# A change to a kernel

A Trainium2 kernel in Tile. Each change is traced through the code before it is run; then its result is given, and at the end why.

## The inputs

From the reference program:

~~~python
D_MODEL = 1024
BATCH = 1
SEQ = 1024
DEPTH = 1
CHUNK = 64
P_DIM = 256
SB_HEAD_DIM = 64
SB_WIDTH = 3 * D_MODEL // 8
SB_HEADS = SB_WIDTH // SB_HEAD_DIM
SB_QBLOCK = 128
ML_HEADS = 4
ML_WIDTH = 3 * D_MODEL // 8
ML_HEAD_DIM = ML_WIDTH // ML_HEADS
CONV_K = 4
SGU_WIDTH = D_MODEL - SB_WIDTH - ML_WIDTH
SGU_GROUPS = 4
SGU_GROUP_DIM = SGU_WIDTH // SGU_GROUPS
SGU_BLOCK = 128
IN_SPLITS = (SB_WIDTH, SB_WIDTH, SB_WIDTH, ML_WIDTH, ML_WIDTH, ML_WIDTH, ML_WIDTH, ML_HEADS, ML_HEADS, SGU_WIDTH, SGU_WIDTH)
N_IN = 3 * SB_WIDTH + 4 * ML_WIDTH + 2 * ML_HEADS + 2 * SGU_WIDTH
N_GROUPS = 4
EXPERTS_PER_GROUP = 8
N_EXPERTS = N_GROUPS * EXPERTS_PER_GROUP
TOP_K = 2
D_EXPERT = D_MODEL // 4
MOE_BLOCK = 512
EPS = 1e-6
kernel_name = "hymba_style_sb_mlstm_gmlp_hmoe_ple"
F32 = jnp.float32
~~~

The reference program's inputs, by name, type and shape:

~~~text
x: float32 [1, 1024, 1024]
p: float32 [1, 1, 1024, 256]
norm1_g: float32 [1, 1024]
w_in: float32 [1, 1024, 3208]
conv_w: float32 [1, 4, 768]
conv_b: float32 [1, 768]
igate_b: float32 [1, 4]
fgate_b: float32 [1, 4]
mnorm_g: float32 [1, 384]
sb_out_g: float32 [1, 384]
sgu_ln_g: float32 [1, 256]
sgu_ln_b: float32 [1, 256]
sgu_w: float32 [1, 4, 128, 128]
sgu_b: float32 [1, 4, 128]
sgu_out_g: float32 [1, 256]
w_out: float32 [1, 1024, 1024]
norm2_g: float32 [1, 1024]
router_gw: float32 [1, 1024, 4]
router_gb: float32 [1, 4]
router_ew: float32 [1, 1024, 32]
router_eb: float32 [1, 32]
w_gate: float32 [1, 32, 1024, 256]
w_up: float32 [1, 32, 1024, 256]
w_down: float32 [1, 32, 256, 1024]
ple_norm_g: float32 [1, 1024]
ple_gate_w: float32 [1, 1024, 1024]
ple_proj_w: float32 [1, 256, 1024]
final_g: float32 [1024]
~~~

## The kernel

This version passes the check below. Parts that the changes do not touch are left out, as marked.

~~~python
import math
from contextlib import ExitStack
import concourse.bass as bass
import concourse.tile as tile
from concourse import mybir
from concourse.bass import ds
from concourse.masks import make_identity
from concourse._compat import with_exitstack
F32 = mybir.dt.float32
F16 = mybir.dt.float16
I32 = mybir.dt.int32
AF = mybir.ActivationFunctionType
OP = mybir.AluOpType
# ... lines 14 to 16 left out
P = 128
S = 1024
D = 1024
NT = S // P
KT = D // P
EPS = 1e-6
SW = 64.0
ISW = 1.0 / SW
# ... lines 25 to 27 left out
HM = 4
# ... lines 29 to 31 left out
NG = 4
# ... lines 33 to 35 left out
NE = 32
EPG = 8
DE = 256
CAP = 128
BIG = 1 << 20
# ... lines 41 to 81 stand in the diff
def hybrid_kernel(ctx, tc, x, p, norm1_g, w_in, conv_w, conv_b, igate_b, fgate_b, mnorm_g, sb_out_g,
                  sgu_ln_g, sgu_ln_b, sgu_w, sgu_b, sgu_out_g, w_out, norm2_g,
                  router_gw, router_gb, router_ew, router_eb, w_gate, w_up, w_down,
                  ple_norm_g, ple_gate_w, ple_proj_w, final_g, out, dbg=None, stop=99):
    nc = tc.nc
    dbg = dbg or {}
    def pool(c, name, bufs=1, side="left", space=None):
        kw = {"space": space} if space is not None else {"side": side, "reuse_waits": "tile"}
        return c.enter_context(tc.tile_pool(name=name, bufs=bufs, **kw))
    const = pool(ctx, "const")
    dram = pool(ctx, "dram", space=DRAM)
    ps = pool(ctx, "ps", 1, space=PSUM)
    small = pool(ctx, "small", 4)
    jk = const.tile([P, D], F16, name="jk")
    turn = {}
    def bank(which, name, dt=F32, n=512):
        i = turn.get(which, 0)
        turn[which] = i + 1
        b = which[i % len(which)]
        return ps.tile([P, n], dt, tag="b" + b, name=name)
# ... lines 102 to 104 left out
    def rows(src, n):
        return bass.AP(tensor=src.tensor, offset=src.offset, ap=[[0, P], [1, n]])
    def rsq(ms, n, cnt, name, tag):
        a = small.tile([P, n], F32, name=name + "a", tag=tag + "a")
        nc.vector.tensor_scalar(a, ms, 1.0 / cnt, EPS, op0=OP.mult, op1=OP.add)
        r = small.tile([P, n], F32, name=name + "r", tag=tag + "r")
        nc.gpsimd.tensor_tensor(r, a, nhalf[:, :n], op=OP.pow)
        return r
    def rnorm(src, n, name, tag):
        ms = small.tile([P, 1], F32, name=name, tag=tag + "m")
        nc.scalar.activation(jk[:, :n], src, AF.Square, accum_out=ms)
        return rsq(ms, 1, n, name, tag)
    def split(hi, lo, src, scale):
        nc.scalar.activation(hi, src, AF.Copy, scale=scale)
        nc.vector.scalar_tensor_tensor(lo, src, scale, hi, op0=OP.mult, op1=OP.subtract)
    def mm3(o, a, w, first, last):
        nc.tensor.matmul(o, a[0], w[0], start=first, stop=False)
        nc.tensor.matmul(o, a[0], w[1], start=False, stop=False)
        nc.tensor.matmul(o, a[1], w[0], start=False, stop=last)
    nc.scalar.preload_act_table_set("natural_log_exp_and_others")
    nhalf = const.tile([P, 8], F32, name="nhalf")
    nc.vector.memset(nhalf, -0.5)
    ident = const.tile([P, P], F32, name="ident")
    make_identity(nc, ident)
    identh = const.tile([P, P], F16, name="identh")
    nc.vector.tensor_copy(identh, ident)
    negm = const.tile([P, P], F16, name="negm")
# ... lines 132 to 138 stand in the diff
    tri = const.tile([P, P], F16, name="tri")
    nc.vector.memset(tri, 1.0)
    nc.gpsimd.affine_select(tri, tri, pattern=[[1, P]], compare_op=OP.is_gt, fill=0.0,
                            base=0, channel_multiplier=-1)
    ones = const.tile([P, P], F16, name="ones")
# ... lines 144 to 150 stand in the diff
    zqk = dram.tile([2 * WM, S], F32, name="zqk")
    zvb = dram.tile([S, HM * (DM + 1)], F32, name="zvb")
    zob = dram.tile([S, WM], F32, name="zob")
    zyc = dram.tile([S, WU], F32, name="zyc")
    mxd = dram.tile([NT * HM, P], F32, name="mxd")
    dcd = dram.tile([NT * HM, 1], F32, name="dcd")
    hn2s = dram.tile([S, 2 * D], F16, name="hn2s")
    h2s = dram.tile([S, D], F32, name="h2s")
    perm = dram.tile([S, 4], I32, name="perm")
    tab = dram.tile([S * NE, 4], I32, name="tab")
    ys = dram.tile([2 * S, D], F32, name="ys")
# ... lines 162 to 175 left out
        def tile(self, shape, dt, tag, name=None, bufs=None):
            offs = self.tags[tag]
            self.n[tag] += 1
            return view(offs[(self.n[tag] - 1) % len(offs)], shape, dt)
# ... lines 180 to 184 left out
    def awake(n, which="7"):
        pz = bank(which, f"awake{n}")
        for _ in range(n):
            nc.tensor.matmul(pz[:, :P], tri, ones, start=True, stop=True)
    def load_w(name, cols, tag="wst"):
# ... lines 190 to 192 left out
        parts = []
        def fetch():
            k0 = 2 * len(parts)
            if k0 == KT:
                return
            st = wp.tile([P, 2, NB], F32, tag)
# ... lines 199 to 204 left out
        for _ in wp.tags[tag]:
            fetch()
        return wh, wl, parts, fetch
    def split_w(W):
        def lo(h, l, st):
            nc.vector.scalar_tensor_tensor(l, st, SW, h, op0=OP.mult, op1=OP.subtract)
            W[3]()
        for n in range(KT // 2):
            if n:
                lo(*W[2][n - 1])
            h, l, st = W[2][n]
# ... lines 216 to 229 left out
    def projN(name, W, n, t, halves=True):
# ... lines 231 to 276 left out
    with ExitStack() as cx:
        xp = pool(cx, "xp", 3, "right")
        g1 = xp.tile([P, D], F32, name="g1", bufs=1)
        vrow = xp.tile([64, P], F32, name="vrow", bufs=1)
        nc.vector.memset(vrow, 0.0)
        xs, rs = {}, {}
        def load(t):
            xs[t] = xp.tile([P, D], F32, name=f"x{t}", tag="x")
            nc.sync.dma_start(xs[t], x[0, t * P:(t + 1) * P, :])
        def root(t):
            rs[t] = rnorm(xs[t], D, f"r1_{t}", "n1")
        def norm(t):
            nc.vector.scalar_tensor_tensor(xs[t], xs[t], rs[t], g1, op0=OP.mult, op1=OP.mult)
        def turned(t):
            sl = slice(t * P, t * P + P)
            pts = []
            for k0 in (0, 4):
                pt = bank("56", f"pt{t}{k0}")
                for k in range(4):
                    nc.tensor.transpose(pt[:, k * P:(k + 1) * P], xs[t][:, (k0 + k) * P:(k0 + k + 1) * P], ident)
                pts.append((k0, pt.rearrange("p (k t) -> p k t", t=P)))
            for k0, pt in pts:
                split(hTh[:, k0:k0 + 4, sl], hTl[:, k0:k0 + 4, sl], pt, 1.0)
        def values(t):
            *_, pz = projN(f"pv{t}", WV, WA, t)
            return pz
        def values_out(t, pz):
# ... lines 304 to 309 stand in the diff
        def others_turned():
            pv = bank("56", "pvec")
            nc.tensor.transpose(pv[:, :64], vrow, ident[:64, :64])
            nc.vector.tensor_copy(vec, pv[:, :64])
            pt = bank("56", "psw")
# ... lines 315 to 317 left out
        sw = xp.tile([P, NG, P], F32, name="sw", bufs=1)
        load(0)
        nc.scalar.dma_start(g1, rows(norm1_g, D))
        with tc.manual_schedule(engines=FOUR):
# ... lines 322 to 334 left out
            for t in range(NT):
# ... lines 336 to 338 left out
                if t + 1 < NT:
                    turned(t + 1)
                if t + 2 < NT:
                    norm(t + 2)
                values_out(t, pz)
                if t + 3 < NT:
                    load(t + 3)
                for _ in range(2 if t == 2 else t < 2):
                    next(sp)
                if 0 < t < 5:
                    for o, src in loads[2 * t - 2:2 * t]:
                        nc.gpsimd.dma_start(o, src)
                if t == 3:
                    nc.gpsimd.dma_start(sw, sgu_w[0].rearrange("g t s -> t g s"))
                    nc.vector.memset(sw[0:64, :, 64:128], 0.0)
                    for _ in sp:
                        pass
                if t == 6:
                    others_turned()
                if t % 4 == 3:
                    for mms, then in proj_qk(0, W0, QKS[0], t // 4):
                        *_, pz = mms
# ... lines 361 to 374 left out
    def sgu(i):
        u, vt = uv[:, i, 0], uv[:, i, 1].rearrange("p (g d) -> p g d", g=NG)
        st = u2.tile([P, NG, 6], F32, name=f"st{i}", tag="st")
# ... lines 378 to 433 left out
        nc.scalar.activation(zr, zr, AF.Exp, scale=-1.0)
# ... lines 435 to 474 left out
        nc.scalar.activation(sg, sg, AF.Exp, scale=-1.0)
# ... lines 476 to 483 left out
    def gate_rows():
        R = NT * HM
# ... lines 486 to 494 left out
        pt = bank("012", "grt")
# ... lines 496 to 510 left out
        pt = bank("012", "gre")
# ... lines 512 to 514 left out
        be = mi[:, HM + R:2 * R + HM]
# ... lines 516 to 520 left out
        pt = bank("012", "grm")
# ... lines 522 to 532 left out
        nc.scalar.activation(e3, m0, AF.Exp, scale=-1.0, bias=gb[:, 2:3])
        yield
        pt = bank("012", "grc")
# ... lines 536 to 540 left out
    def w_out_all():
        def fetch(k):
            st = wp.tile([P, D], F32, "wo")
            nc.sync.dma_start(st, w_out[0, k * P:(k + 1) * P, :])
            return st
# ... lines 546 to 551 left out
    class Step:
        def __init__(self, h, i):
            self.h, self.i, self.n = h, i, (i + 1) * P
        def scores(self):
# ... lines 556 to 559 left out
            for s0 in range(0, n, 512):
# ... lines 561 to 563 left out
                last = s0 + m == n
# ... lines 565 to 584 left out
        def turned(self):
            h, i = self.h, self.i
            self.t = []
            for s0 in range(0, i + 1, 4):
                m = min(4, i + 1 - s0)
                pt = bank("56", f"at{h}{i}{s0}")
                for b in range(m):
                    nc.tensor.transpose(pt[:, b * P:(b + 1) * P], self.zc[:, (s0 + b) * P:(s0 + b + 1) * P], ident)
                self.t.append((m, pt))
# ... lines 594 to 616 left out
        def norm(self):
            i = self.i
            r = rnorm(ya[:, i], WA, f"ra{i}", "na")
            yield
            nc.vector.scalar_tensor_tensor(ya[:, i], ya[:, i], r, gy[:, 0:WA], op0=OP.mult, op1=OP.mult)
            tap("y", lambda d: d[i * P:(i + 1) * P, 0:WA], ya[:, i])
    bc = lambda a, n: a.unsqueeze(2).to_broadcast([P, HM, n])
    v97 = lambda a: a[:, :HM * 97].rearrange("p (h d) -> p h d", d=97)
    class Rows:
        def __init__(self, c):
            self.c, self.sl, self.early, self.po = c, slice(c * P, c * P + P), c < 2, {}
        def tile(self, shape, tag, bufs=1):
            if self.early:
                return wp.tile(shape, F32, tag)
            return m3.tile(shape, F32, name=f"{tag}{self.c}", tag=tag, bufs=bufs)
        def bank(self, which, name):
            return bank("012" if self.early else which, name)
# ... lines 634 to 644 left out
        def load_y(self):
            self.yc = self.tile([P, WU], "ycl", 2)
            nc.sync.dma_start(self.yc, zyc[self.sl, :])
# ... lines 648 to 744 left out
        def out_mm(self, nh, j0=0, j1=KT):
# ... lines 746 to 769 left out
            self.hl = o2.tile([P, 2, D], F16, name=f"hl{t}", tag="hl")
# ... lines 771 to 777 left out
        def hidden(self):
            t = self.c
            self.hT = o2.tile([P, 2, KT, P], F16, name=f"h2T{t}", tag="h2T", bufs=1)
            for a in range(2):
                pt = bank("67", f"h2t{t}{a}", F16, 1024)
                for k in range(KT):
                    nc.tensor.transpose(pt[:, k * P:(k + 1) * P], self.hl[:, a, k * P:(k + 1) * P], identh)
                (nc.vector.tensor_copy if a and t < NT - 1 else nc.scalar.copy)(self.hT[:, a], pt.rearrange("p (k t) -> p k t", t=P))
# ... lines 786 to 844 left out
        def slots(self, which="4"):
# ... lines 846 to 858 left out
            slot = sm(NE, "slot")
# ... lines 860 to 866 left out
        def placed(self, which="4"):
            self.slots(which)
            self.send()
        def send(self):
# ... lines 871 to 874 left out
            for k in range(2):
                nc.gpsimd.tensor_copy(si[:, k:k + 1], sf[:, k:k + 1])
                s_ = nc.gpsimd.indirect_dma_start(
# ... lines 878 to 882 left out
    def projections():
# ... lines 884 to 891 left out
        W = load_w(*jobs[0][:2])
        for _ in split_w(W):
# ... lines 894 to 909 left out
        for n, job in enumerate(jobs):
# ... lines 911 to 915 left out
            W = nxt
    KMAP = (0, 1, 2, 6, 3, 4, 5, 7)
    T = [Rows(c) for c in range(NT)]
    with tc.manual_schedule(engines=FOUR):
# ... lines 920 to 922 left out
        done = 0
# ... lines 924 to 984 left out
    lo = pool(cO, "lo", 1, "right")
# ... lines 986 to 1005 left out
    def clear(a):
        nc.sync.dma_start(ys.rearrange("(a q) (b n) -> a q b n", q=P, b=2)[a], zero.unsqueeze(1).to_broadcast([P, 2, 512]))
    wi = lo.tile([P, 4], F32, name="wi")
    nc.gpsimd.iota(wi, pattern=[[-1, 4]], base=4, channel_multiplier=0, allow_small_or_imprecise_dtypes=True)
    ei = lo.tile([P, NE], F32, name="ei")
    nc.gpsimd.iota(ei, pattern=[[1, NE]], base=0, channel_multiplier=0, allow_small_or_imprecise_dtypes=True)
    vals = const.tile([P, NT, 2, 4], I32, name="vals")
# ... lines 1013 to 1020 stand in the diff
    seen = lo.tile([P, 2], F32, name="seen")
    nc.vector.memset(seen, 0.0)
    tok = lo.tile([P, NT], F16, name="tok")
    nc.gpsimd.iota(tok, pattern=[[P, NT]], base=0, channel_multiplier=1, allow_small_or_imprecise_dtypes=True)
    head = const.tile([P, 2], I32, name="head")
    Macc = const.tile([P, NE], F16, name="Macc")
# ... lines 1027 to 1029 left out
    ysc = []
    class Expert:
        def __init__(self, e, w, g, wx=None, tb=None, xg=None):
            self.e, self.w, self.g, self.wx, self.tb, self.xg = e, w, g, wx, tb, xg
            self.st, self.slot, self.xT = [None] * 3, [None] * 3, None
            self.ids = head[:, e:e + 1] if e in (0, 1) else None
        def fetch(self, slot, a, q=nc.sync):
            self.slot[a] = slot
# ... lines 1038 to 1044 stand in the diff
                self.gw = [self.g.tile([P, KT, 2 * DE], F16, name=f"g{p_}{self.e}", tag=f"g{p_}") for p_ in "hl"]
            cs = slice(a * DE, (a + 1) * DE)
            ks = slice(0, KT) if half is None else slice(half * 4, half * 4 + 4)
# ... lines 1048 to 1056 stand in the diff
                self.dw = [self.wx.tile([P, 2, D], F16, name=f"d{p_}{self.e}", tag=f"d{p_}", bufs=NDW) for p_ in "hl"]
            split(self.dw[0], self.dw[1], self.st[2], SW)
            self.free(2)
        def gather(self):
            if self.ids is None:
                self.ids = self.tb[:, 0:1]
            nc.gpsimd.indirect_dma_start(
                out=self.xg.rearrange("p a k n -> p (a k n)"), out_offset=None, in_=hn2s,
                in_offset=bass.IndirectOffsetOnAxis(ap=self.ids, axis=0),
                bounds_check=S - 1, oob_is_err=False)
        def room(self):
            return self.wx.tile([P, 2, KT, P], F16, name=f"xT{self.e}", tag="xT", bufs=1)
        def turned(self):
            self.xT = self.xT or self.room()
            for a in range(2):
                pt = bank("01", f"xt{self.e}{a}", F16, 1024)
                for k in range(KT):
                    nc.tensor.transpose(pt[:, k * P:(k + 1) * P], self.xg[:, a, k], identh)
                (nc.vector.tensor_copy if a else nc.scalar.copy)(self.xT[:, a], pt.rearrange("p (k t) -> p k t", t=P))
        def up(self, a=None):
            if not a:
                self.pg = bank("23", f"pg{self.e}")
            cs = slice(0, 2 * DE) if a is None else slice(a * DE, a * DE + DE)
            for k in range(KT):
# ... lines 1081 to 1095 stand in the diff
            for nh in range(2):
                ns = slice(nh * 512, nh * 512 + 512)
                pd = bank("56", f"pd{self.e}{nh}")
                for k in range(2):
                    mm3(pd, (self.hT[:, 0, k], self.hT[:, 1, k]), (self.dw[0][:, k, ns], self.dw[1][:, k, ns]),
                        k == 0, k == 1)
                self.pd.append(pd)
        def scaled(self):
            self.yo = self.wx.tile([P, D], F32, name=f"yo{self.e}", tag="yo", bufs=1 if self.e == "o" else NYO)
            for nh, pd in enumerate(self.pd):
                nc.scalar.activation(self.yo[:, nh * 512:nh * 512 + 512], pd, AF.Copy, scale=self.tb.bitcast(F32)[:, 2:3])
        def scatter(self):
            s_ = nc.gpsimd.indirect_dma_start(
                out=ys, out_offset=bass.IndirectOffsetOnAxis(ap=self.tb[:, 1:2], axis=0),
                in_=self.yo, in_offset=None, bounds_check=2 * S - 1, oob_is_err=False)
            if self.e != "o":
                for o in ysc:
# ... lines 1113 to 1127 stand in the diff
        def __init__(self):
# ... lines 1129 to 1150 stand in the diff
            e, a = parts.pop(0)
            E[e].fetch(ready.pop(0), a, q)
    feed(len(ready))
    def at_(c, f, *a):
        if 0 <= c < NT:
            getattr(T[c], f)(*a)
    with tc.manual_schedule(engines=FOUR):
        T[0].turned()
# ... lines 1159 to 1214 left out
        T[n].hidden()
# ... lines 1216 to 1219 left out
        T[n].slots("0")
        last = bank("2", "last")[:, 0:2]
        T[n].count(last)
        nc.vector.tensor_tensor(head, seen, last, op=OP.add)
# ... lines 1224 to 1230 stand in the diff
            spare.append(pool(ctx, "ws4").tile([P, 2 * D], F32, name="ws4"))
        ws2 = pool(ctx, "ws2", 1, "right")
# ... lines 1233 to 1247 stand in the diff
            for t in range(NT):
                nc.tensor.matmul(pcn[:, NE:], ones, LE[:, t], start=(t == 0), stop=(t == NT - 1))
            nc.vector.tensor_copy(cnt[:, 0], pcn[0:1, :NE])
            nc.vector.scalar_tensor_tensor(cnt[:, 1], pcn[0:1, NE:], float(-S), cnt[:, 1], op0=OP.mult, op1=OP.add)
            nc.vector.tensor_reduce(mxc, cnt, axis=AX.XY, op=OP.max)
            nc.vector.tensor_copy(mxi, mxc)
            nc.vector.tensor_copy(cnti, cnt[:, 0])
            nc.vector.tensor_copy(done[:, 1:], pcn[:, NE:])
            nc.gpsimd.dma_start(tabs, tab[0:P * NE].rearrange("(q e) c -> q e c", e=NE))
# ... lines 1257 to 1269 stand in the diff
            T[t].weights()
            T[t].send()
        counts()
    def at_e(e, f, *a):
        if 0 <= e < NE:
            getattr(E[e], f)(*a)
# ... lines 1276 to 1283 stand in the diff
            with tc.For_i(0, NE) as e:
                with tc.For_i(0, S // CAP) as b:
                    n_e = nc.values_load(cnti[:, ds(e, 1)], min_val=0, max_val=S)
                    n_b = nc.values_load(least[:, ds(b, 1)], min_val=0, max_val=S)
# ... lines 1288 to 1298 stand in the diff
    def refill(e):
        while retired[0] < KEEP(e) and ready:
            retired[0] += 1
            kept.append(ready.pop(0))
        feed(min(len(ready), len(parts)))
    retired = [0]
# ... lines 1305 to 1311 stand in the diff
        nc.vector.tensor_tensor(R.own[:, :, 1:], LE[:, :, 1:], LE[:, :, :-1], op=OP.subtract)
        nc.gpsimd.memset(R.acc[:, 0], 0.0)
        for t in range(1, NT):
            nc.gpsimd.tensor_tensor(R.acc[:, t], R.acc[:, t - 1], R.own[:, t - 1], op=OP.add)
    def ranked():
        pk = bank("7", "rank")[:, :NT * NE]
        nc.tensor.matmul(pk, tri, R.own.rearrange("p t e -> p (t e)"), start=True, stop=False)
        nc.tensor.matmul(pk, ones, R.acc.rearrange("p t e -> p (t e)"), start=False, stop=True)
        w = R.s[:, D:D + NT * NE].rearrange("p (t e) -> p t e", e=NE)
        nc.vector.tensor_tensor(w, pk.rearrange("p (t e) -> p t e", e=NE),
                                done[:, :NE].unsqueeze(1).to_broadcast([P, NT, NE]), op=OP.add)
        nc.vector.tensor_tensor(w, w, R.own, op=OP.mult)
# ... lines 1324 to 1478 stand in the diff
        'ple_norm_g', 'ple_gate_w', 'ple_proj_w', 'final_g']
_OUTS = [((1, 1024, 1024), 'float32')]
def kernel(**inputs):
# ... lines 1482 to 1488 left out
    for name in _INS:
        a = _np.ascontiguousarray(inputs[name])
        arrays[f"in_{name}_dram"] = a
        args.append(nc.dram_tensor(f"in_{name}_dram", a.shape, _mybir.dt.from_np(a.dtype), kind="ExternalInput").ap())
    for i, (shape, dtype) in enumerate(_OUTS):
        dt = _mybir.dt.from_np(_np.dtype(dtype))
        args.append(nc.dram_tensor(f"out_{i}_dram", shape, dt, kind="ExternalOutput").ap())
# ... lines 1496 to 1500 left out
~~~

## The check

Each version is built for the chip and then run in the instruction-level simulator with its race detector on. The run must end, and the outputs must be finite and agree with the reference within bounds. A version can fail by a data race, a semaphore race, a deadlock, NaN or inf, wrong values, a read of memory that it has not written, or a refusal by the build. The simulator fills memory that was never written with NaN and refuses most reads of bytes that still belong to an earlier tile. Tile gives a tile its slot at its first write; tiles of one tag take their slots in the order in which the code first writes them, while other ready work may be reordered; a deadlock over slots is found when the kernel is built.

## Change 1, to the kernel above

~~~diff
--- before.py
+++ after.py
@@ -41,41 +41,40 @@
 ZCLAMP = 40.0
 NB = WM + 8
 DEBUG=0
-NWS2 = 4
+NWS2 = 5
 NWS3 = 4
-EARLY = 7
+EARLY = 8
 NX = 3
-SEQ = 31
+HS = 16.0
+CUT = 320
 NDW = 2
 NYO = 2
-GW = {7: (0, 1), 8: (2, 3), 9: (4,)}
+GW = {6: (0,), 7: (1,), 8: (2,), 9: (3,), 10: (4,)}
 GLAG = 1
-RANK = 4
+TAIL = 4
+RANK = 2
 SETS = (9, 30)
-TILES = ((11, 13), (14, 16), (17, 19), (21, 23), (25, 27))
-AFTER = (9, 12, 14, 19, 23, 28, 30)
+TILES = ((10, 13), (14, 17), (17, 20), (21, 24), (25, 28))
+AFTER = (8, 12, 14, 19, 23, 28, 30)
 from collections import defaultdict
 _p = defaultdict(list)
 def add(k, *ops): _p[k] += ops
 for t, (L, C) in enumerate(TILES):
     add((L, "turned"), ("load", t))
-    add((L + 1, "hidden"), ("add", t), ("embed", t))
-    add((L + 1, "gate"), ("norm", t))
+    add((L + 1, "late"), ("add", t))
+    add((L + 2, "mid"), ("rms", t))
+    add((L + 2, "late"), ("norm", t))
+    add((L + 2, "mid"), ("embed", t))
     add((C, "up"), ("turned", t))
     for i in range(2):
         add((C + i, "mm"), ("mm", t, i))
+        add((C + i, "emb"), ("emb", t, i))
         add((C + i, "gate"), ("gate", t, i), ("square", t, i))
-    add((C + 2, "up"), ("out", t))
+    add((C + 2, "mid"), ("out", t))
+    add((C + 2, "gate"), ("send", t))
 add((30, "turned"), ("load", 5))
-add((31, "up"), ("embed", 5), ("add", 5))
-add((31, "turned"), ("norm", 5), ("turned", 5), ("mm", 5, 0, "7", "23"))
-add((31, "hidden"), ("load", 6, 1), ("gate", 5, 0), ("square", 5, 0))
-add((NE, 0), ("mm", 5, 1, "4", "23"), ("load", 7, 0, 0), ("embed", 6), ("add", 6), ("norm", 6), ("gate", 5, 1), ("square", 5, 1))
-add((NE, 1), ("turned", 6), ("out", 5), ("mm", 6, 0, "7", "23"), ("embed", 7), ("add", 7), ("gate", 6, 0), ("square", 6, 0), ("norm", 7))
-add((NE, 2), ("mm", 6, 1, "4", "23"), ("turned", 7), ("gate", 6, 1), ("square", 6, 1))
-add((NE, 3), ("mm", 7, 0, "7", "23"), ("out", 6), ("gate", 7, 0), ("square", 7, 0), ("mm", 7, 1, "4", "23"), ("gate", 7, 1), ("square", 7, 1), ("out", 7))
 PLAN = dict(_p)
-KEEP = lambda e: min(8, max(0, e - 2))
+KEEP = lambda e: min(8, max(0, e - 4))
 HALVES = {3: (0,), 4: (1,), 5: (2,), 6: (3,), 7: (4, 5), 8: (6, 7)}
 FOUR = {mybir.EngineType.PE, mybir.EngineType.Activation, mybir.EngineType.DVE, mybir.EngineType.Pool}
 @with_exitstack
@@ -132,7 +131,9 @@
     nc.vector.memset(negm, 0.0)
     nc.gpsimd.affine_select(negm, negm, pattern=[[-1, P]], compare_op=OP.is_gt, fill=-60000.0,
                             base=0, channel_multiplier=1)
-    wmask = const.tile([P, P], F32, name="wmask")
+    wc = const.tile([P, 2 * P], F32, name="wc")
+    COLS = wc[:, P:].rearrange("p (n t h) -> p n t h", n=4, h=HM)
+    wmask = wc[:, :P]
     nc.vector.memset(wmask, 0.0)
     nc.gpsimd.affine_select(wmask, wmask, pattern=[[1, P]], compare_op=OP.is_ge, fill=-1e30,
                             base=0, channel_multiplier=-1)
@@ -144,7 +145,6 @@
     nc.vector.memset(ones, 1.0)
     one1 = const.tile([P, 1], F32, name="one1")
     nc.vector.memset(one1, 1.0)
-    COLS = const.tile([P, 4, NT, HM], F32, name="COLS")
     gv = const.tile([P, 2, 64], F32, name="gv")
     gates = gv[:, 0].rearrange("p (q t h) -> p q t h", q=2, h=HM)
     vec = gv[:, 1]
@@ -304,6 +304,7 @@
             split(V[:, t, :, 0, :], V[:, t, :, 1, :], pz[:, :WA].rearrange("p (h d) -> p h d", d=DA), ISW)
         loads = [(vrow[16:40], conv_w[0].rearrange("j (k c) -> (j k) c", c=P)),
                  (vrow[40:46], conv_b[0].rearrange("(k c) -> k c", c=P)), (vrow[46:50], sgu_b[0]),
+                 (vrow[50:58], ple_norm_g[0].rearrange("(k c) -> k c", c=P)),
                  (gy[:, 0:WA], rows(sb_out_g, WA)), (gy[:, WA:WA + WM], rows(mnorm_g, WM)),
                  (gy[:, WA + WM:], rows(sgu_out_g, WU)),
                  (lgb[:, 0], rows(sgu_ln_g, WU)), (lgb[:, 1], rows(sgu_ln_b, WU))]
@@ -1013,8 +1014,10 @@
     for k in range(2):
         nc.gpsimd.iota(vals[:, :, k, 0], pattern=[[P, NT]], base=0, channel_multiplier=1)
         nc.gpsimd.iota(vals[:, :, k, 1], pattern=[[2 * P, NT]], base=k, channel_multiplier=2)
-    nc.gpsimd.memset(vals[:, :, :, 3:4], 0)
     vf32 = vals.bitcast(F32)
+    nc.gpsimd.memset(vals[:, :, 1, 3:4], 0)
+    g3 = vf32[:, :, 0, 3]
+    nc.vector.tensor_scalar(g3, vec[:, 50:58], SW, None, op0=OP.mult)
     places = lo.tile([P, P], F16, name="places")
     nc.gpsimd.iota(places, pattern=[[1, P]], base=-S, channel_multiplier=0, allow_small_or_imprecise_dtypes=True)
     marked = lo.tile([P, 2, 2, P], F16, name="marked")
@@ -1038,7 +1041,7 @@
             self.st[a] = slot.rearrange("p (k n) -> p k n", k=KT if a < 2 else 2)
             q.dma_start(self.st[a], self.w[a].rearrange("(k q) n -> q k n", q=P))
         def free(self, a, now=True):
-            if now and self.e != "o":
+            if now:
                 ready.append(self.slot[a])
         def split_g(self, a, half=None):
             if a == 0 and not half:
@@ -1048,9 +1051,8 @@
             split(self.gw[0][:, ks, cs], self.gw[1][:, ks, cs], self.st[a][:, ks], SW)
             self.free(a, half != 0)
         def split_d(self):
-            if self.e == "o":
-                self.dw = [self.g.tile([P, KT, 2 * DE], F16, name=f"d{p_}o", tag=f"g{p_}").rearrange("p k n -> p (k n)")
-                           [:, :2 * D].rearrange("p (k n) -> p k n", k=2) for p_ in "hl"]
+            if hasattr(self, "dw"):
+                pass
             elif self.e == 0:
                 self.dw = [yaf[:, a * D:(a + 1) * D].bitcast(F16).rearrange("p (k n) -> p k n", k=2) for a in range(2)]
             else:
@@ -1081,15 +1083,14 @@
                 mm3(self.pg[:, cs], (self.xT[:, 0, k], self.xT[:, 1, k]), (self.gw[0][:, k, cs], self.gw[1][:, k, cs]),
                     k == 0, k == KT - 1)
         def act(self):
-            sg_ = self.wx.tile([P, DE], F32, name=f"sgl{self.e}", tag="sgl", bufs=1)
-            nc.scalar.activation(sg_, self.pg[:, :DE], AF.Silu, scale=ISW)
-            self.hm = self.wx.tile([P, DE], F32, name=f"hm{self.e}", tag="hm")
-            nc.vector.scalar_tensor_tensor(self.hm, self.pg[:, DE:], ISW, sg_, op0=OP.mult, op1=OP.mult)
+            self.hm = wc
+            nc.scalar.activation(wc, self.pg[:, :DE], AF.Silu, scale=ISW)
+            nc.vector.scalar_tensor_tensor(wc, self.pg[:, DE:], ISW, wc, op0=OP.mult, op1=OP.mult)
         def hidden(self):
-            ph = bank("4", f"ph{self.e}")
+            ph = bank("0", f"ph{self.e}")
             for k in range(2):
                 nc.tensor.transpose(ph[:, k * P:(k + 1) * P], self.hm[:, k * P:(k + 1) * P], ident)
-            self.hT = self.wx.tile([P, 2, 2, P], F16, name=f"hT{self.e}", tag="hT")
+            self.hT = self.wx.tile([P, 2, 2, P], F16, name=f"hT{self.e}", tag="hT", bufs=1)
             split(self.hT[:, 0], self.hT[:, 1], ph[:, :2 * P].rearrange("p (k t) -> p k t", t=P), 1.0)
         def down(self):
             self.pd = []
@@ -1113,15 +1114,31 @@
                     tc.declare_no_dep(s_.ins, o.ins, reason="distinct rows")
                 ysc.append(s_)
         def run(self):
+            def part(src, n):
+                st = self.wx.tile([P, D], F32, name="wst", tag="wst")
+                nc.sync.dma_start(st.rearrange("p (k n) -> p k n", n=n), src.rearrange("(k q) n -> q k n", q=P))
+                w = [self.wx.tile([P, D], F16, name=f"w{p_}o", tag=f"w{p_}") for p_ in "hl"]
+                split(w[0], w[1], st, SW)
+                return [v.rearrange("p (k n) -> p k n", n=n) for v in w]
+            self.gather()
+            self.turned()
+            self.pg = bank("23", "pgo")
             for a in range(2):
-                self.fetch(self.wx.tile([P, 2 * D], F32, name="wst", tag="wst"), a)
-                self.split_g(a)
-            self.gather()
-            for f in (self.turned, self.up, self.act, self.hidden):
-                f()
-            self.fetch(self.wx.tile([P, 2 * D], F32, name="wst", tag="wst"), 2)
-            for f in (self.split_d, self.down, self.scaled, self.scatter):
-                f()
+                o = self.pg[:, a * DE:(a + 1) * DE]
+                for k in range(KT):
+                    if k % 4 == 0:
+                        w = part(self.w[a][k * P:(k + 4) * P, :], DE)
+                    mm3(o, (self.xT[:, 0, k], self.xT[:, 1, k]), (w[0][:, k % 4], w[1][:, k % 4]), k == 0, k == KT - 1)
+            self.act()
+            self.hidden()
+            self.pd = [bank("56", f"pdo{nh}") for nh in range(2)]
+            for k in range(2):
+                w = part(self.w[2][k * P:(k + 1) * P, :], D)
+                for nh in range(2):
+                    ns = slice(nh * 512, nh * 512 + 512)
+                    mm3(self.pd[nh], (self.hT[:, 0, k], self.hT[:, 1, k]), (w[0][:, 0, ns], w[1][:, 0, ns]), k == 0, k == 1)
+            self.scaled()
+            self.scatter()
     E = [Expert(e, (w_gate[0, e], w_up[0, e], w_down[0, e]), gpool) for e in range(NE)]
     yaf = ya.rearrange("p t n -> p (t n)")
     class GateW:
@@ -1129,22 +1146,23 @@
             self.st, self.slot = [None] * 5, [None] * 5
         def fetch(self, slot, a, q=nc.sync):
             self.slot[a] = slot
-            k = KT if a < 4 else 2
-            src = ple_gate_w[0][:, a * DE:(a + 1) * DE] if a < 4 else ple_proj_w[0]
-            self.st[a] = slot.rearrange("p (k n) -> p k n", k=k)
+            src = ple_gate_w[0][a * 2 * P:(a + 1) * 2 * P] if a < 4 else ple_proj_w[0]
+            self.st[a] = slot.rearrange("p (k n) -> p k n", k=2)
             q.dma_start(self.st[a], src.rearrange("(k q) n -> q k n", q=P))
         def split(self, a, hi, lo):
-            split(hi, lo, self.st[a], SW)
+            if a < 4:
+                for k in range(2):
+                    split(hi[:, k], lo[:, k], self.st[a][:, k], g3[:, 2 * a + k:2 * a + k + 1])
+            else:
+                split(hi, lo, self.st[a], SW)
             ready.append(self.slot[a])
     E.append(GateW())
     parts = [(0, 0), (0, 1), (1, 0), (1, 1), (0, 2)]
     for e in range(NE):
-        if e + 2 <= SEQ:
+        if e + 2 < NE:
             parts += [(e + 2, 0), (e + 2, 1)]
         if e:
             parts += [(e, 2)]
-        if SEQ <= e < NE - 1:
-            parts += [(e + 1, 0), (e + 1, 1)]
         parts += [(NE, a) for a in GW.get(e, ())]
     def feed(n, q=nc.sync):
         for _ in range(n):
@@ -1224,7 +1242,7 @@
         cO.close()
         cM.close()
         cR.close()
-        fg, g3 = yaf[:, 0:D], yaf[:, D:2 * D]
+        fg = yaf[:, 0:D]
         ws3 = pool(ctx, "ws3")
         kept, spare = [], [ws3.tile([P, 2 * D], F32, name=f"ws3{i}") for i in range(3)]
         if NWS3 > 3:
@@ -1233,15 +1251,11 @@
         xgp = pool(ctx, "xgp", 1, "right")
         tabs = xgp.tile([P, NE, 4], I32, name="tabs")
         cnt = xgp.tile([1, 2, NE], F32, name="cnt")
-        mxi = xgp.tile([1, 1], I32, name="mxi")
+        most = xgp.tile([1, 2], I32, name="most")
+        mxi, mxc = most[:, 0:1], most.bitcast(F32)[:, 1:2]
         cnti = xgp.tile([1, NE], I32, name="cnti")
-        mxc = xgp.tile([1, 1], F32, name="mxc")
         done = xgp.tile([P, NE + 1], F32, name="done")
         order = xgp.tile([P, NT, 4], I32, name="order")
-        nc.gpsimd.memset(cnt, 0.0)
-        nc.gpsimd.memset(done[:, 0:1], 0.0)
-        for t in range(NT - 1):
-            nc.gpsimd.memset(cnt[:, 1, AFTER[t]:AFTER[t] + 1], float(S * P * (t + 1)))
         def counts():
             pcn = bank("2", "pcn")[:, :2 * NE]
             nc.tensor.matmul(pcn[:, :NE], ones, Macc, start=True, stop=True)
@@ -1257,13 +1271,17 @@
         xgs = [xgp.tile([P, 2, KT, P], F16, name=f"xg{i}") for i in range(NX - 1)]
         xgs.append(yaf[:, 2 * D:].bitcast(F16).rearrange("p (a k n) -> p a k n", a=2, k=KT))
         assert NX == 3
-        spare[3:3] = [ws2.tile([P, 2 * D], F32, name=f"ws2{i}") for i in range(NWS2)]
+        spare[3:3] = [ws2.tile([P, 2 * D], F32, name=f"ws2{i}") for i in range(NWS2)][::-1]
         ready[0:0] = spare[:EARLY]
         feed(EARLY)
         for e in range(2):
             E[e].xg = xgs[e]
         E[0].gather()
         E[1].gather()
+        nc.gpsimd.memset(cnt, 0.0)
+        nc.gpsimd.memset(done[:, 0:1], 0.0)
+        for t in range(NT - 1):
+            nc.gpsimd.memset(cnt[:, 1, AFTER[t]:AFTER[t] + 1], float(S * P * (t + 1)))
         ready[0:0] = spare[EARLY:]
         feed(len(spare) - EARLY, nc.gpsimd)
         for t in (n - 2, n - 1, n):
@@ -1276,8 +1294,11 @@
     over = nc.values_load(mxi, min_val=0, max_val=S * S)
     with tc.If(over > CAP):
         with tc.tile_pool(name="ovc", bufs=1, side="right") as ovc:
+            xo = ovc.tile([P, 2, KT, P], F16, name="xTo")
             late = ovc.tile([1, 1], F32, name="late")
             nc.vector.tensor_reduce(late, cnt[:, 1], axis=AX.X, op=OP.max)
+            lateh = ovc.tile([1, 1], F16, name="lateh")
+            nc.vector.tensor_scalar(lateh, late, 0.0, 2.0 * S, op0=OP.is_gt, op1=OP.mult)
             least = ovc.tile([1, S // CAP], I32, name="least")
             nc.gpsimd.iota(least, pattern=[[CAP, S // CAP]], base=0, channel_multiplier=0)
             nc.vector.tensor_scalar(least[:, 0:1], late, 0.0, float(S), op0=OP.is_le, op1=OP.mult)
@@ -1288,11 +1309,16 @@
                     with tc.If(n_e > n_b):
                         sq = lambda w: w[0, ds(e, 1)].rearrange("o k n -> (o k) n")
                         more = Expert("o", (sq(w_gate), sq(w_up), sq(w_down)), ovc, ovc, None, xgs[-1])
-                        more.xT = more.room()
+                        more.xT = xo
                         more.tb = ovc.tile([P, 4], I32, name="tbo")
                         nc.gpsimd.dma_start(more.tb, tab.rearrange("(b q e) c -> b q e c", q=CAP, e=NE)
                                             [ds(b, 1), :, ds(e, 1), :].rearrange("b q e c -> q (b e c)"))
                         more.run()
+            pl = bank("4", "late")[:, :1]
+            nc.tensor.matmul(pl, ones[0:1, :], lateh, start=True, stop=True)
+            gone = ovc.tile([P, 1], F32, name="gone")
+            nc.vector.tensor_copy(gone, pl)
+            nc.vector.tensor_scalar(tabs[:, :, 1], tabs[:, :, 1], gone, None, op0=OP.add)
     wx = pool(ctx, "wx", 2, "right")
     for e in range(NE):
         E[e].tb, E[e].xg, E[e].wx = tabs[:, e], xgs[e % NX], wx
@@ -1305,7 +1331,7 @@
     def slot():
         return (kept or ready).pop(0)
     def ranks():
-        R.s = slot()
+        R.s = yaf[:, :2 * D]
         f = R.s.bitcast(F16).rearrange("p (a t e) -> p a t e", a=8, e=NE)
         R.own, R.acc = f[:, 0, :NT], f[:, 1, :NT]
         nc.vector.tensor_copy(R.own[:, :, 0:1], LE[:, :, 0:1])
@@ -1324,155 +1350,249 @@
         R.at = R.s[:, D + NT * NE:D + NT * NE + NT]
         nc.vector.tensor_reduce(R.at, w, axis=AX.X, op=OP.add)
         R.pos = R.s.bitcast(I32)[:, 3 * D // 2:3 * D // 2 + NT]
-    def reorder():
-        sent = []
-        for t in range(NT):
+    sent = []
+    def reorder(*ts):
+        for t in ts:
             nc.gpsimd.tensor_copy(R.pos[:, t:t + 1], R.at[:, t:t + 1])
             s_ = nc.gpsimd.indirect_dma_start(
                 out=perm, out_offset=bass.IndirectOffsetOnAxis(ap=R.pos[:, t:t + 1], axis=0), in_=vals[:, t, 0, :], in_offset=None)
             for o in sent:
                 tc.declare_no_dep(s_.ins, o.ins, reason="distinct rows")
             sent.append(s_)
-        kept.append(R.s)
-        nc.gpsimd.dma_start(order, perm.rearrange("(t q) c -> q t c", q=P))
     class R:
         pass
     W = E[NE]
     def gate_w(a):
-        nh, n = a // 2, a % 2
-        if n == 0:
-            pg_.append([slot().bitcast(F16).rearrange("p (k n) -> p k n", k=KT) for _ in "hl"])
-        W.split(a, *(w[:, :, n * DE:(n + 1) * DE] for w in pg_[nh]))
+        if a % 2 == 0:
+            pg_.append([slot().bitcast(F16).rearrange("p (k n) -> p k n", k=4) for _ in "hl"])
+        W.split(a, *(w[:, a % 2 * 2:a % 2 * 2 + 2] for w in pg_[a // 2]))
     def proj_w():
         pw.append(slot().bitcast(F16).rearrange("p (a k n) -> p a k n", a=2, k=2))
         W.split(4, pw[0][:, 0], pw[0][:, 1])
     pg_, pw, sets = [], [], []
     def new_set():
         a, b, c = (slot() for _ in range(3))
-        sets.append(((a[:, :D], a[:, D:]), b, c[:, :D].bitcast(F16).rearrange("p (a k t) -> p a k t", a=2, k=KT), c[:, D:]))
+        sets.append(((a[:, :D], a[:, D:]), b, c[:, :D].bitcast(F16).rearrange("p (a k t) -> p a k t", a=2, k=KT),
+                     c[:, D:D + 512], c[:, D + 512:D + 768], c[:, D + 768:].bitcast(F16).rearrange("p (a k t) -> p a k t", a=2, k=2)))
     outs = []
     class Gate:
         def __init__(self, t):
-            self.t = t
+            self.pgs = {}
+            self.t, self.eng = t, nc.vector if t > NT - TAIL else nc.gpsimd
         def rows(self, out, src):
-            nc.gpsimd.indirect_dma_start(out=out, out_offset=None, in_=src,
+            return nc.gpsimd.indirect_dma_start(out=out, out_offset=None, in_=src,
                                          in_offset=bass.IndirectOffsetOnAxis(ap=order[:, self.t, 0:1], axis=0),
                                          bounds_check=S - 1, oob_is_err=False)
-        def load(self, s=0, n=None):
-            assert len(ysc) > (AFTER + (NE - 1,))[self.t]
-            h, self.y0, self.hT, self.gt = sets[s]
+        def load(self, *a):
+            self.load_h(*a)
+            self.load_y()
+        def load_h(self, s=0, n=None):
+            h, self.y0, self.hT, self.gt, self.pin, self.pT = sets[s]
             self.h3 = h[self.t % 2 if n is None else n]
-            self.pin = wx.tile([P, 2 * P], F32, name=f"pin{self.t}", tag="pin", bufs=1)
             self.rows(self.h3, h2s)
             self.rows(self.pin, p[0, 0])
-            self.rows(self.y0, ys.rearrange("(s k) n -> s (k n)", k=2))
+        def load_y(self):
+            assert len(ysc) > (AFTER + (NE - 1,))[self.t]
+            y_ = self.rows(self.y0, ys.rearrange("(s k) n -> s (k n)", k=2))
+            for e, s_ in enumerate(ysc):
+                if e > (AFTER + (NE,))[self.t]:
+                    tc.declare_no_dep(y_.ins, s_.ins, reason="rows of other tokens, or the same again")
+            seen_by.append((self.t, y_))
         def add(self):
             for a in range(2):
-                nc.vector.tensor_tensor(self.h3, self.h3, self.y0[:, a * D:(a + 1) * D], op=OP.add)
+                self.eng.tensor_tensor(self.h3, self.h3, self.y0[:, a * D:(a + 1) * D], op=OP.add)
+        def rms(self):
             ms = small.tile([P, 1], F32, name=f"ms{self.t}", tag="ms")
             nc.scalar.activation(jk, self.h3, AF.Square, accum_out=ms)
             self.r = rsq(ms, 1, D, f"rg{self.t}", "n3")
         def norm(self):
             self.hn = self.y0[:, :D]
-            nc.vector.scalar_tensor_tensor(self.hn, self.h3, self.r, g3, op0=OP.mult, op1=OP.mult)
-        def embed(self):
-            pt = bank("01", f"ptr{self.t}")[:, :2 * P]
+            self.eng.tensor_scalar(self.hn, self.h3, self.r, None, op0=OP.mult)
+        def embed(self, which="7"):
+            pt = bank(which, f"ptr{self.t}")[:, :2 * P]
             for k in range(2):
                 nc.tensor.transpose(pt[:, k * P:(k + 1) * P], self.pin[:, k * P:(k + 1) * P], ident)
-            self.pT = wx.tile([P, 2, 2, P], F16, name=f"pT{self.t}", tag="pT")
             split(self.pT[:, 0], self.pT[:, 1], pt.rearrange("p (k t) -> p k t", k=2), 1.0)
-        def turned(self):
+        def turned(self, which="74"):
             for k0 in range(0, KT, 4):
-                pt = bank("01", f"h3t{self.t}{k0}")
+                pt = bank(which[k0 // 4], f"h3t{self.t}{k0}")
                 for k in range(4):
                     nc.tensor.transpose(pt[:, k * P:(k + 1) * P], self.hn[:, (k0 + k) * P:(k0 + k + 1) * P], ident)
-                split(self.hT[:, 0, k0:k0 + 4], self.hT[:, 1, k0:k0 + 4], pt.rearrange("p (k t) -> p k t", t=P), 1.0)
-        def mm(self, nh, be="4", bg="7"):
+                split(self.hT[:, 0, k0:k0 + 4], self.hT[:, 1, k0:k0 + 4], pt.rearrange("p (k t) -> p k t", t=P), HS)
+        def mm(self, nh, which="7", cuts=(0, 512)):
+            for a, b in zip(cuts, cuts[1:]):
+                pg = bank(which, f"pgt{self.t}{nh}" + "b" * (a > 0))
+                for k in range(KT):
+                    mm3(pg[:, :b - a], (self.hT[:, 0, k], self.hT[:, 1, k]), [w[:, k % 4, nh * 512 + a:nh * 512 + b] for w in pg_[k // 4]],
+                        k == 0, k == KT - 1)
+                self.pgs[nh, a] = pg
+        def emb(self, nh, which="4"):
             ns = slice(nh * 512, nh * 512 + 512)
-            self.pd = bank(be, f"ppd{self.t}{nh}")
+            self.pd = bank(which, f"ppd{self.t}{nh}")
             for k in range(2):
                 mm3(self.pd, (self.pT[:, 0, k], self.pT[:, 1, k]), (pw[0][:, 0, k, ns], pw[0][:, 1, k, ns]), k == 0, k == 1)
-            self.pg = bank(bg, f"pgt{self.t}{nh}")
-            for k in range(KT):
-                mm3(self.pg, (self.hT[:, 0, k], self.hT[:, 1, k]), (pg_[nh][0][:, k], pg_[nh][1][:, k]), k == 0, k == KT - 1)
-        def gate(self, nh):
-            ns = slice(nh * 512, nh * 512 + 512)
-            nc.scalar.activation(self.gt[:, ns], self.pg, AF.Tanh, scale=0.5 * ISW)
-            nc.vector.scalar_tensor_tensor(self.gt[:, ns], self.gt[:, ns], 1.0, self.pd, op0=OP.add, op1=OP.mult)
-            nc.vector.scalar_tensor_tensor(self.h3[:, ns], self.gt[:, ns], 0.5 * ISW, self.h3[:, ns], op0=OP.mult, op1=OP.add)
-        def square(self, nh):
+        def gate(self, nh, a=0, b=512):
+            cs, ns = slice(a, b), slice(nh * 512 + a, nh * 512 + b)
+            nc.scalar.activation(self.gt[:, cs], self.pgs[nh, a][:, :b - a], AF.Tanh, scale=0.5 * ISW / HS)
+            nc.vector.scalar_tensor_tensor(self.gt[:, cs], self.gt[:, cs], 1.0, self.pd[:, cs], op0=OP.add, op1=OP.mult)
+            nc.vector.scalar_tensor_tensor(self.h3[:, ns], self.gt[:, cs], 0.5 * ISW, self.h3[:, ns], op0=OP.mult, op1=OP.add)
+        def square(self, nh, a=0, b=512):
             if nh == 0:
                 self.sq = small.tile([P, 2], F32, name=f"sq{self.t}", tag="sq")
-            nc.scalar.activation(jk[:, :512], self.h3[:, nh * 512:nh * 512 + 512], AF.Square,
-                                 accum_out=self.sq[:, nh:nh + 1])
+            nc.scalar.activation(jk[:, :b - a], self.h3[:, nh * 512 + a:nh * 512 + b], AF.Square, accum_out=self.sq[:, nh:nh + 1])
+        def summed(self):
+            self.ms = small.tile([P, 1], F32, name=f"ms{self.t}", tag="ms")
+            nc.vector.tensor_scalar(self.ms, self.sq[:, 0:1], 1.0 / D, EPS, op0=OP.mult, op1=OP.add)
+        def more(self):
+            nc.vector.scalar_tensor_tensor(self.ms, self.sq[:, 1:2], 1.0 / D, self.ms, op0=OP.mult, op1=OP.add)
+        def gained(self, a, b, eng=nc.vector):
+            eng.tensor_tensor(self.h3[:, a:b], self.h3[:, a:b], fg[:, a:b], op=OP.mult)
+        def last(self):
+            self.r = small.tile([P, 1], F32, name="rl", tag="n4r")
+            nc.gpsimd.tensor_tensor(self.r, self.ms, nhalf[:, :1], op=OP.pow)
+            nc.vector.tensor_scalar(self.h3[:, 384:], self.h3[:, 384:], self.r, None, op0=OP.mult)
+            nc.scalar.activation(self.h3[:, :384], self.h3[:, :384], AF.Copy, scale=self.r)
+            self.away()
         def out(self):
             nc.vector.tensor_tensor(self.sq[:, 0:1], self.sq[:, 0:1], self.sq[:, 1:2], op=OP.add)
-            r = rsq(self.sq[:, 0:1], 1, D, f"rf{self.t}", "n4")
-            nc.vector.scalar_tensor_tensor(self.h3, self.h3, r, fg, op0=OP.mult, op1=OP.mult)
+            self.r = rsq(self.sq[:, 0:1], 1, D, f"rf{self.t}", "n4")
+        def send(self):
+            if self.eng is nc.vector:
+                nc.vector.scalar_tensor_tensor(self.h3, self.h3, self.r, fg, op0=OP.mult, op1=OP.mult)
+            else:
+                self.eng.tensor_scalar(self.h3, self.h3, self.r, None, op0=OP.mult)
+                self.gained(0, D, self.eng)
+            self.away()
+        def away(self):
             s_ = nc.gpsimd.indirect_dma_start(
                 out=out[0], out_offset=bass.IndirectOffsetOnAxis(ap=order[:, self.t, 0:1], axis=0), in_=self.h3, in_offset=None)
             for o in outs:
                 tc.declare_no_dep(s_.ins, o.ins, reason="distinct rows")
             outs.append(s_)
+    seen_by = []
     G = [Gate(t) for t in range(NT)]
+    def scatter(e):
+        if e >= 0:
+            E[e].scatter()
+            for t, y_ in seen_by:
+                if e > (AFTER + (NE,))[t]:
+                    tc.declare_no_dep(ysc[-1].ins, y_.ins, reason="rows of other tokens, or the same again")
     def plan(e, point):
-        for f, t, *a in PLAN.get((e, point), ()):
+        for f, t, *a in PLAN.pop((e, point), ()):
             getattr(G[t], f)(*a)
     with tc.manual_schedule(engines=FOUR):
         nc.scalar.activation(jk[:, :1], vf32[:, n, 1, 2:3], AF.Silu)
         E[0].turned()
         E[2].gather()
         E[0].split_d()
-        for e in range(NE):
+        for e in range(NE - 1):
             refill(e)
-            if e <= SEQ:
-                at_e(e - 2, "scatter")
+            scatter(e - 2)
             at_e(e + NX, "gather")
             if e == RANK:
                 ranks()
-            if e == RANK + 1:
-                reorder()
+            if RANK < e <= RANK + 4:
+                reorder(2 * (e - RANK - 1), 2 * (e - RANK - 1) + 1)
+            if e == RANK + 6:
+                nc.gpsimd.dma_start(order, perm.rearrange("(t q) c -> q t c", q=P))
                 nc.gpsimd.dma_start(fg, rows(final_g, D))
-                nc.gpsimd.dma_start(g3, rows(ple_norm_g, D))
             E[e].up()
             plan(e, "up")
-            if e >= SEQ:
-                at_e(e - 1, "down")
-                E[e].split_d()
             E[e].act()
-            if e >= SEQ:
-                at_e(e - 1, "scaled")
-                at_e(e - 1, "scatter")
-            at_e(e + 1, "turned")
+            E[e + 1].turned()
+            if e == NE - 2:
+                E[e + 1].dw = [w.rearrange("p (k n) -> p k n", k=2) for w in slot().bitcast(F16).rearrange("p (a n) -> a p n", a=2)]
+                E[e + 1].split_d()
             plan(e, "turned")
-            E[e].hidden()
-            plan(e, "hidden")
+            plan(e, "mm")
+            at_e(e - 1, "down")
             if e == RANK:
                 ranked()
-            if e + 2 <= SEQ:
+            if e + 2 < NE:
                 E[e + 2].split_g(0)
+            plan(e, "mid")
+            if e + 2 < NE:
                 E[e + 2].split_g(1)
-            elif e < NE - 1:
-                E[e + 1].split_g(0)
-                E[e + 1].split_g(1)
-            if e < SEQ:
-                plan(e, "mm")
-                at_e(e - 1, "down")
-                if e:
-                    E[e].split_d()
-                for a in GW.get(e - GLAG, ()):
-                    gate_w(a) if a < 4 else proj_w()
-                if e in SETS:
-                    new_set()
-                plan(e, "gate")
-                at_e(e - 1, "scaled")
+            plan(e, "late")
+            E[e].hidden()
+            plan(e, "emb")
+            if e:
+                E[e].split_d()
+            for a in GW.get(e - GLAG, ()):
+                gate_w(a) if a < 4 else proj_w()
+            if e in SETS:
+                new_set()
+            at_e(e - 1, "scaled")
+            plan(e, "gate")
             plan(e, "end")
-        plan(NE, "pre")
-        E[NE - 1].down()
-        E[NE - 1].scaled()
-        E[NE - 1].scatter()
-        for n in range(20):
-            plan(NE, n)
+        a, z = NE - 2, NE - 1
+        scatter(a - 1)
+        G[6].load_h(1)
+        E[z].up()
+        E[z].act()
+        G[5].embed("7")
+        E[a].down()
+        E[a].scaled()
+        scatter(a)
+        G[5].add()
+        E[z].hidden()
+        G[5].rms()
+        G[5].norm()
+        G[7].load_h(0, 0)
+        E[z].down()
+        E[z].scaled()
+        G[6].load_y()
+        scatter(z)
+        G[5].turned("01")
+        G[7].load_y()
+        G[5].mm(0, "23")
+        G[5].emb(0, "7")
+        G[5].gate(0)
+        G[5].square(0)
+        G[6].embed("0")
+        G[6].add()
+        G[6].rms()
+        G[6].norm()
+        G[5].mm(1, "23")
+        G[5].emb(1, "4")
+        G[6].turned("01")
+        G[5].gate(1)
+        G[5].square(1)
+        G[6].mm(0, "23")
+        G[6].emb(0, "7")
+        G[5].out()
+        G[5].send()
+        G[6].gate(0)
+        G[6].square(0)
+        G[7].embed("0")
+        G[7].add()
+        G[7].rms()
+        G[7].norm()
+        G[6].mm(1, "23")
+        G[6].emb(1, "4")
+        G[7].turned("01")
+        G[6].gate(1)
+        G[6].square(1)
+        G[7].emb(0, "7")
+        G[7].mm(0, "23")
+        G[6].out()
+        G[6].send()
+        G[7].gate(0)
+        G[7].square(0)
+        G[7].emb(1, "4")
+        G[7].summed()
+        G[7].gained(0, 512)
+        G[7].mm(1, "23", (0, CUT, 512))
+        G[7].gate(1, 0, CUT)
+        G[7].square(1, 0, CUT)
+        G[7].more()
+        G[7].gained(512, 512 + CUT)
+        G[7].gate(1, CUT, 512)
+        G[7].square(1, CUT, 512)
+        G[7].gained(512 + CUT, D)
+        G[7].more()
+        G[7].last()
+    assert not PLAN, PLAN
 _INS = ['x', 'p', 'norm1_g', 'w_in', 'conv_w', 'conv_b', 'igate_b', 'fgate_b', 'mnorm_g', 'sb_out_g',
         'sgu_ln_g', 'sgu_ln_b', 'sgu_w', 'sgu_b', 'sgu_out_g', 'w_out', 'norm2_g',
         'router_gw', 'router_gb', 'router_ew', 'router_eb', 'w_gate', 'w_up', 'w_down',
~~~

### Trace

1. Hunks in order.
 - Constants: NWS2 5, EARLY 8, GW one part per expert, RANK 2, new TILES/AFTER, PLAN points `mid`, `late`, `emb`; KEEP starts later.
 - `wc` [P, 256] F32 holds `wmask` and `COLS`, later `hm`.
 - `loads` gains `(vrow[50:58], ple_norm_g...)` as its fourth entry.
 - `vals[..., 0, 3]` becomes `g3`, from `vec[:, 50:58]`.
 - `Expert`: `free`, `split_d`, `act` (into `wc`), `hidden` (bank 0, `hT` bufs 1), and `run` with 4-chunk parts.
 - `GateW` takes row blocks scaled by `g3`; `parts` is simplified.
 - `fg` alone in `yaf`; `most` merges `mxi` and `mxc`; the `cnt` memsets move later; `ws2` is reversed.
 - Overflow block: `xTo`, `lateh`, `gone`, an offset added to `tabs[:, :, 1]`.
 - `R.s` becomes part of `yaf`; `reorder` is split; `Gate` is rewritten; there is an explicit tail and `assert not PLAN`.

2. PLAN: are all keys popped?
 - Loop e runs 0..30 and asks for up, turned, mm, mid, late, emb, gate and end.
 - First tile (L=10, C=13): load 10, add 11 late, rms and embed 12 mid, norm 12 late, turned 13 up, send 15 gate.
 - Last tile (25, 28): out (30, mid), send (30, gate), both reached; (30, "turned") is popped too.
 - Every key is popped, so the assertion holds.

3. `assert len(ysc) > (AFTER + (NE - 1,))[self.t]`.
 - t=0 at e=10: `scatter(8)` has run, 9 > 8. t=1 at 14: 13 > 12. t=2 at 17: 16 > 14. t=3 at 21: 20 > 19. t=4 at 25: 24 > 23. t=5 at 30: 29 > 28.
 - t=6: `load_y` follows `scatter(a)`, 31 > 30, and t=7 follows `scatter(z)`, 32 > 31.
 - `sets[0]` exists from e=9 and `sets[1]` from e=30, before `G[6].load_h(1)`. Closed.

4. `loads`: how many entries, and who issues them?
 - Before: three `vrow` entries, three `gy` entries, two `lgb` entries, eight in all.
 - After: index 0 vrow[16:40], 1 vrow[40:46], 2 vrow[46:50], 3 vrow[50:58], 4 to 6 `gy`, 7 `lgb[:, 0]`, 8 `lgb[:, 1]`. Nine in all.
 - The consumer is an unchanged line: `if 0 < t < 5:` with `for o, src in loads[2 * t - 2:2 * t]:`.
 - t=1 issues 0,1; t=2 issues 2,3; t=3 issues 4,5; t=4 issues 6,7. At t=5 the condition is false.
 - Index 8, `(lgb[:, 1], rows(sgu_ln_b, WU))`, is issued by no printed line.

5. Could another line write `lgb[:, 1]`? The slices covered the old eight entries exactly, so the old code needed no remainder loop. The diff changes nothing else near `loads`. The allocation of `lgb` and its reader in `sgu` stand in left-out lines. The entry's source is the layer-norm bias of the SGU, whose only printed use of the input is this entry; a LayerNorm with gain `lgb[:, 0]` and bias `lgb[:, 1]` in `sgu(i)` is what the passing version computed. A memset in a left-out line would have been redundant before. So `sgu` reads 256 columns per partition that nothing wrote.

6. The new entry itself: `vrow` is [64, 128], rows 50..57 fit, and index 3 goes out at t=2, before `others_turned` at t=6. `pv[:, :64]` is transposed and copied to `vec`, so columns 50:58 hold the eight gain blocks. `g3` then reads written bytes, as far as the printed lines go.

7. `wc` as `hm`: does expert 0's `act` overwrite `COLS` or `wmask` while in use? Both are mixer data, and the expert loop comes after `cM.close()`; the same tile carries the order through Tile's tracking. In `act`, `scalar_tensor_tensor(wc, self.pg[:, DE:], ISW, wc)` has one PSUM input and one SBUF input, which is legal under the Trainium skill's PSUM page (at most one tensor input from PSUM). Next `E[e+1].act` follows `E[e].hidden`. Closed.

8. `yaf` reuse: `E[0].dw` fills `yaf[:, :2 * D]` and is read by `at_e(0, "down")` at e=1; `ranks()` writes there at e=2, after it in code order. `reorder` runs at e=3..6 with pairs (0,1) to (6,7); `order` and `fg` are loaded at e=8. The first user of `order` is the load at e=10. `xgs[2]` is `yaf[:, 2 * D:]`, disjoint. Closed.

9. New operands on Pool: `self.eng.tensor_scalar(self.hn, self.h3, self.r, None, ...)` and the adds touch SBUF only; `last` uses Pool for the [P, 1] power. No Pool operand is in PSUM. `gone` comes from PSUM through `nc.vector.tensor_copy`. `ones[0:1, :]` with `lateh` [1, 1] gives [128, 1] in one bank; 2048 is exact in F16. No build refusal appears here.

10. `E[e + 1].dw` at e=30: a [P, 2048] F32 slot seen as F16 is 4096 wide, split in two of 2048, then k=2 by 1024. The shape agrees with `down`. `split_d` skips on `hasattr` and calls `free(2)`. The initial length of `ready` is left out, so the slot supply cannot be fully counted.

11. `run`: `part` cuts 512 rows by 256 into [P, 4, 256] = 1024 columns, and 128 rows by 1024 into [P, 1, 1024]; both fit [P, D]. Each weight half accumulates alone in its columns of `pg`; the first group is finished before the second starts. Closing the first group before the second `first_mm` fits the Trainium skill's PSUM page.

12. Weighing. Nothing printed makes the build refuse or deadlock. The certain fault is step 4: `lgb[:, 1]` loses its DMA on every schedule, and the SGU stage, which runs early, reads it. The bytes are either NaN fill or another tile's, so the run should stop on that read; should the simulator let it flow, NaN would reach the outputs. The forecast is a read of memory never written, with NaN as the nearest alternative.

Verdict before the run: it reads memory that it has not written, or goes out of bounds (chance of passing: 4 in 100).

### Result

The version read memory that it had not written, or went out of bounds.

~~~text
RuntimeError: Attempt to read data for sbuf tensor wol_118 (id: 19) accessed memory that's uninitialized
~~~

## Trying a fix

Steps 4 and 5 found this fault: the ninth entry of `loads` is never issued. The message's `wol_118` (id 19) is likely the storage behind `lgb`, whose allocation is left out. Admitting t=5 issues `loads[8:10]`, which is exactly the missing DMA.

~~~diff
--- before.py
+++ after.py
@@ -347,5 +347,5 @@
                 for _ in range(2 if t == 2 else t < 2):
                     next(sp)
-                if 0 < t < 5:
+                if 0 < t < 6:
                     for o, src in loads[2 * t - 2:2 * t]:
                         nc.gpsimd.dma_start(o, src)
~~~

At t=5 the slice yields only `lgb[:, 1]`, so all nine entries go out once, and the `vrow` rows still precede `others_turned` at t=6. Tile orders the added DMA before its reader. The link from `wol_118` to `lgb` rests on left-out lines. The larger risk is a second fault in the long rewrite that this early stop hid: weight slot supply, the overflow block, or the undeclared dependencies of gathers and scatters. Chance of passing: 72 in 100.

The patched version passed the check.

The pass confirms that issuing `loads[8]` clears the message and that no further fault shows in this check; the patched version was not run on a chip. That `wol_118` holds `lgb` rests on left-out lines, as the try says. The patch cures the fault: it adds one DMA that the program lacked, orders nothing else and gives up no part of the change. A range that follows `len(loads)` would serve as well.

## Why change 1 failed

The deciding rule is that a read needs an earlier write; it comes from the message and the check, and the count comes from the code. Before the change `loads` had eight entries, which the four slices of two covered exactly; that protected the same loop. On a chip the bias would be whatever SBUF held, so the result would likely be wrong (not run).

The trace in hindsight. The forecast was right, by the right cause, and step 4 decided it. Recounted and agreeing: the `ysc` lengths of step 3 (9, 13, 16, 20, 24, 29, 31, 32), the reorder pairs at e=3 to 6, and `order` loaded at e=8.

Step 5 rested on left-out lines for the allocation of `lgb` and its reader. The results support its inference, but the message names a tensor that the trace did not foresee. Step 10 left the slot supply open; the pass of the patched version settles it for the build and the simulator. The trace named no second fault, and none showed.

To carry over. When an entry is added to a list that a loop consumes in fixed slices, multiply trips by slice width and compare with the new length; what is dropped stands at the end of the list, and is not the new entry when that one is inserted earlier, as here.
